# Attention pipeline of the stream step: sigmoids moved one step behind the scores, and head loads split into key/query and value parts with their own semaphores

A Trainium2 kernel in raw Bass, reviewed for correctness before it was run.

## The reference

~~~python
import jax, jax.numpy as jnp
from jax import lax
import numpy as np
D_MODEL = 1024
BATCH = 1
SEQ = 2048
DEPTH = 1
DEC_BATCH = 1
DEC_SEQ = 64
PAST_LEN = 128
CHUNK = 64
CONV_CH = 512
CONV_WIDTH = 31
N_HEADS = 8
HEAD_DIM = 64
ATTN_W = N_HEADS * HEAD_DIM
MIX_W = CONV_CH + ATTN_W
IN_COLS = 2 * CONV_CH + 3 * ATTN_W
D_FF = 4 * D_MODEL
Q_BLOCK = 128
EPS = 1e-6
kernel_name = "hymba_conformer_stickbreaking_stream_step"
def _rmsnorm(x, g):
    xf = x.astype(jnp.float32)
    y = xf * lax.rsqrt(jnp.mean(xf * xf, axis=-1, keepdims=True) + EPS)
    return (y * g.astype(jnp.float32)).astype(x.dtype)
def _layernorm(x, g, b):
    xf = x.astype(jnp.float32)
    mu = jnp.mean(xf, axis=-1, keepdims=True)
    xc = xf - mu
    y = xc * lax.rsqrt(jnp.mean(xc * xc, axis=-1, keepdims=True) + EPS)
    return (y * g.astype(jnp.float32) + b.astype(jnp.float32)).astype(x.dtype)
def _causal_dwconv(u_ext, w):
    c = w.shape[-1]
    return lax.conv_general_dilated(
        u_ext, w.reshape(CONV_WIDTH, 1, c).astype(u_ext.dtype),
        window_strides=(1,), padding='VALID',
        dimension_numbers=('NWC', 'WIO', 'NWC'), feature_group_count=c)
def _sb_block(qb, qpos, k, v, kpos):
    scale = HEAD_DIM ** -0.5
    z = jnp.einsum('bqhd,bkhd->bhqk', qb.astype(jnp.float32), k.astype(jnp.float32)) * scale
    mask = kpos[None, :] < qpos[:, None]
    log_1m_beta = jnp.where(mask, jax.nn.log_sigmoid(-z), 0.0)
    between = lax.cumsum(log_1m_beta, axis=3, reverse=True) - log_1m_beta
    a = jnp.where(mask, jnp.exp(jax.nn.log_sigmoid(z) + between), 0.0)
    return jnp.einsum('bhqk,bkhd->bqhd', a, v.astype(jnp.float32)).astype(v.dtype)
def _stick_breaking(q, k, v, q_pos, k_pos):
    b, t, h, d = q.shape
    blk = Q_BLOCK if t % Q_BLOCK == 0 else t
    nblk = t // blk
    qb = q.reshape(b, nblk, blk, h, d).transpose(1, 0, 2, 3, 4)
    pb = q_pos.reshape(nblk, blk)
    out = lax.map(lambda args: _sb_block(args[0], args[1], k, v, k_pos), (qb, pb))
    return out.transpose(1, 0, 2, 3, 4).reshape(b, t, h, d)
def _layer(x, past_conv, past_k, past_v, g_mix, w_in, w_dw, b_dw, g_cn, b_cn, w_pw,
           g_q, g_k, w_out, g_ff, w_ff1, w_ff2):
    b, t, _ = x.shape
    n_past = past_k.shape[1]
    h = _rmsnorm(x, g_mix)
    proj = h @ w_in
    a, gate, q, k, v = jnp.split(
        proj, [CONV_CH, 2 * CONV_CH, 2 * CONV_CH + ATTN_W, 2 * CONV_CH + 2 * ATTN_W], axis=-1)
    u = a * jax.nn.sigmoid(gate)
    u_ext = jnp.concatenate([past_conv.astype(u.dtype), u], axis=1)
    c = _causal_dwconv(u_ext, w_dw) + b_dw
    c = jax.nn.silu(_layernorm(c, g_cn, b_cn)) @ w_pw
    new_conv = u_ext[:, u_ext.shape[1] - (CONV_WIDTH - 1):]
    q = _rmsnorm(q.reshape(b, t, N_HEADS, HEAD_DIM), g_q)
    k = _rmsnorm(k.reshape(b, t, N_HEADS, HEAD_DIM), g_k)
    v = v.reshape(b, t, N_HEADS, HEAD_DIM)
    k_all = jnp.concatenate([past_k.astype(k.dtype), k], axis=1)
    v_all = jnp.concatenate([past_v.astype(v.dtype), v], axis=1)
    k_pos = jnp.arange(n_past + t, dtype=jnp.int32)
    q_pos = n_past + jnp.arange(t, dtype=jnp.int32)
    o = _stick_breaking(q, k_all, v_all, q_pos, k_pos)
    x = x + jnp.concatenate([c, o.reshape(b, t, ATTN_W)], axis=-1) @ w_out
    f = jax.nn.relu(_rmsnorm(x, g_ff) @ w_ff1)
    x = x + (f * f) @ w_ff2
    return x, k, v, new_conv
def setup_inputs(seed: int = 0) -> dict:
    key = jax.random.key(seed)
    ks = jax.random.split(key, 20)
    f32 = jnp.float32
    def nrm(k, shape, scale):
        return jax.random.normal(k, shape, f32) * scale
    return {
        "x_prompt": nrm(ks[0], (BATCH, SEQ, D_MODEL), 1.0),
        "x_sample": nrm(ks[1], (DEC_BATCH, DEC_SEQ, D_MODEL), 1.0),
        "cache_k": nrm(ks[2], (DEPTH, DEC_BATCH, PAST_LEN, N_HEADS, HEAD_DIM), 1.0),
        "cache_v": nrm(ks[3], (DEPTH, DEC_BATCH, PAST_LEN, N_HEADS, HEAD_DIM), 1.0),
        "state_conv": nrm(ks[4], (DEPTH, DEC_BATCH, CONV_WIDTH - 1, CONV_CH), 0.5),
        "g_mix": 1.0 + nrm(ks[5], (DEPTH, D_MODEL), 0.02),
        "w_in": nrm(ks[6], (DEPTH, D_MODEL, IN_COLS), D_MODEL ** -0.5),
        "w_dw": nrm(ks[7], (DEPTH, CONV_WIDTH, CONV_CH), CONV_WIDTH ** -0.5),
        "b_dw": nrm(ks[8], (DEPTH, CONV_CH), 0.02),
        "g_cn": 1.0 + nrm(ks[9], (DEPTH, CONV_CH), 0.02),
        "b_cn": nrm(ks[10], (DEPTH, CONV_CH), 0.02),
        "w_pw": nrm(ks[11], (DEPTH, CONV_CH, CONV_CH), CONV_CH ** -0.5),
        "g_q": 1.0 + nrm(ks[12], (DEPTH, HEAD_DIM), 0.02),
        "g_k": 1.0 + nrm(ks[13], (DEPTH, HEAD_DIM), 0.02),
        "w_out": nrm(ks[14], (DEPTH, MIX_W, D_MODEL), MIX_W ** -0.5),
        "g_ff": 1.0 + nrm(ks[15], (DEPTH, D_MODEL), 0.02),
        "w_ff1": nrm(ks[16], (DEPTH, D_MODEL, D_FF), D_MODEL ** -0.5),
        "w_ff2": nrm(ks[17], (DEPTH, D_FF, D_MODEL), D_FF ** -0.5),
    }
def reference(x_prompt, x_sample, cache_k, cache_v, state_conv, g_mix, w_in, w_dw, b_dw,
              g_cn, b_cn, w_pw, g_q, g_k, w_out, g_ff, w_ff1, w_ff2):
    assert x_sample.shape[1] <= CHUNK
    bp = x_prompt.shape[0]
    hp = x_prompt
    hs = x_sample
    kp, vp, cp, ksl, vsl, csl = [], [], [], [], [], []
    empty_kv = jnp.zeros((bp, 0, N_HEADS, HEAD_DIM), x_prompt.dtype)
    zero_conv = jnp.zeros((bp, CONV_WIDTH - 1, CONV_CH), x_prompt.dtype)
    for l in range(DEPTH):
        w = (g_mix[l], w_in[l], w_dw[l], b_dw[l], g_cn[l], b_cn[l], w_pw[l],
             g_q[l], g_k[l], w_out[l], g_ff[l], w_ff1[l], w_ff2[l])
        hp, k_new, v_new, conv_new = _layer(hp, zero_conv, empty_kv, empty_kv, *w)
        kp.append(k_new); vp.append(v_new); cp.append(conv_new)
        hs, k_new, v_new, conv_new = _layer(hs, state_conv[l], cache_k[l], cache_v[l], *w)
        ksl.append(k_new); vsl.append(v_new); csl.append(conv_new)
    return (hp, hs, jnp.stack(kp), jnp.stack(vp), jnp.stack(cp),
            jnp.stack(ksl), jnp.stack(vsl), jnp.stack(csl))
_drawn_inputs = setup_inputs
def setup_inputs(seed=0):
    import zlib
    import numpy as np
    out = dict(_drawn_inputs(seed))
    spreads = {}
    factors = {'b_dw': 3.84, 'g_cn': 6.157, 'b_cn': 6.816, 'g_q': 37.504, 'g_k': 7.89, 'g_ff': 3.448}
    for name, (base, spread) in spreads.items():
        noise = np.random.default_rng([zlib.crc32(name.encode()), seed]).standard_normal(out[name].shape)
        drawn = base * np.exp(spread * noise) if base else spread * noise
        out[name] = __import__('jax').numpy.asarray(drawn.astype(out[name].dtype))
    for name, factor in factors.items():
        out[name] = (out[name] * factor).astype(out[name].dtype)
    return out
~~~

## The kernel before

This version passed the check below.

Parts that the change does not touch are left out, as marked.

~~~python
import concourse.bass as bass
from concourse import mybir
from collections import namedtuple
from contextlib import ExitStack
F32 = mybir.dt.float32
F32R = mybir.dt.float32r
ALU = mybir.AluOpType
ACT = mybir.ActivationFunctionType
AX = mybir.AxisListType
P = 128
D = 1024
KD = D // P
SEQ, DEC, PAST = 2048, 64, 128
NH, HD = 8, 64
AW = NH * HD
CC, CW = 512, 31
CB = CC // P
HIST = CW - 1
FF = 4096
EPS = 1e-6
BANK = 512
CHUNK = 512
NC = SEQ // CHUNK
TMAX = CHUNK + DEC
SLAB = 1024
RAW = 4
RING = 8
GROUPS = 24
G_AG, G_K, G_V, G_Q, G_PW, G_OUT, G_FF = 0, 2, 3, 4, 5, 6, 8
FFE = FF // P // 4
SMP = CHUNK + HIST
CVW = SMP + DEC
SCAN, TURN, VALUES, OUTPUT = 1, 3, 4, 5
NO_LIMIT, EXCLUDED = 3e38, -1e4
def tiles(c):
    t = [(P * i, P) for i in range(CHUNK // P)]
    return t + [(CHUNK, DEC)] if c == NC - 1 else t
def splits(c):
    return [(0, TMAX // 2), (TMAX // 2, TMAX // 2)] if c == NC - 1 else [(0, CHUNK)]
def conv_pieces(c):
    return [(0, 0, CHUNK)] + ([(SMP, CHUNK, DEC)] if c == NC - 1 else [])
def passes(c):
    prompt = [[(P * i, P, CHUNK * c + P * (i + 1)) for i in (2 * p, 2 * p + 1)] for p in range(2)]
    out = [(0, prompt)]
    if c == NC - 1:
        out.append((1, [[(0, DEC, PAST + DEC)]]))
    return out
Piece = namedtuple("Piece", "head p t q0 r a0 n diag last ends m x tg v ob")
# ... lines 49 to 53 left out
def att_sequence(kind, pairs):
    seq, m, x, tg, v = [], 0, 0, 0, 0
    for head in range(round_heads(kind)):
        for p, pair in enumerate(pairs):
            parts = [(SLAB, 2 * SLAB), (0, SLAB)] if pair[0][2] > SLAB else [(0, SLAB)]
            for part, (a, b) in enumerate(parts):
                for t, (q0, r, keys) in enumerate(pair):
                    n = min(keys, b) - a
                    diag, last, ends = part == 0, part == len(parts) - 1, t == len(pair) - 1
                    seq.append(Piece(head, p, t, q0, r, a, n, diag, last, ends, m, x, tg, v, head * len(pairs) + p))
                    m += diag
                    x += not last
                    tg += len(key_groups(a, n))
                    v += ends
    return seq
def behind(k, delay, pieces, first):
    j = k - delay
    if j < 0:
        return None if first else (-1, j + pieces)
    return (0, j) if j < pieces else None
def build(nc, x_prompt, x_sample, cache_k, cache_v, state_conv, g_mix, w_in, w_dw, b_dw, g_cn, b_cn, w_pw,
# ... lines 75 to 77 left out
    with ctx:
# ... lines 79 to 143 left out
        KB, VB, QB = SEQ * 4, (SEQ // P) * P * 4, 2 * CHUNK * 4
# ... lines 145 to 156 left out
        ps = ctx.enter_context(nc.psum_tensor("ps", [P, 8, BANK], F32))
        k_d = nc.dram_tensor("k_scratch", [NH, P, SEQ], F32).ap()
        v_d = nc.dram_tensor("v_scratch", [NH, P, SEQ // P, P], F32).ap()
        q_d = nc.dram_tensor("q_scratch", [NH, P, SEQ + DEC], F32).ap()
        ks_d = nc.dram_tensor("ks_scratch", [NH, P, PAST + DEC], F32).ap()
        vs_d = nc.dram_tensor("vs_scratch", [NH, P, 2, P], F32).ap()
        def sem(name):
            return ctx.enter_context(nc.semaphore(name))
        raw_in = [sem(f"raw_in{j}") for j in range(RAW)]
        hi_done, lo_done = sem("hi_done"), sem("lo_done")
        consts, rows_in, vec_t, vec_ok, ch_start, gains_in = (sem(n) for n in (
            "consts", "rows_in", "vec_t", "vec_ok", "ch_start", "gains_in"))
        ck_in, cv_in, ck_hi, ck_lo, cv_hi, cv_lo, ckT_ps, ckT_ok, cache_out = (sem(n) for n in (
            "ck_in", "cv_in", "ck_hi", "ck_lo", "cv_hi", "cv_lo", "ckT_ps", "ckT_ok", "cache_out"))
        x_in = [sem(f"x_in{i}") for i in range(5)]
        grow_in, n_ss, n_var, n_rstd, n_xn, n_tp, n_hi, n_lo = (sem(n) for n in (
            "grow_in", "n_ss", "n_var", "n_rstd", "n_xn", "n_tp", "n_hi", "n_lo"))
        ag_ps, ag_sig, ag_u, hist_ok, taps = (sem(n) for n in ("ag_ps", "ag_sig", "ag_u", "hist_ok", "taps"))
        kvq_ps, kvq_cp, kq_sq, kq_ss, kq_var, kq_rs, kq_mul, kq_n, pk_hi, pk_lo, v_lo, kqT_ps, kqT_ok = (sem(n) for n in (
            "kvq_ps", "kvq_cp", "kq_sq", "kq_ss", "kq_var", "kq_rs", "kq_mul", "kq_n", "pk_hi", "pk_lo", "v_lo",
            "kqT_ps", "kqT_ok"))
        kn_out = [sem(f"kn_out{i}") for i in range(2)]
        vo_out = [sem(f"vo_out{i}") for i in range(2)]
        vp_out, kT_out, qT_out = sem("vp_out"), sem("kT_out"), sem("qT_out")
        sd_ok, nwt = sem("sd_ok"), sem("nwt")
        mean_ps, xc_ok, sq_ok, var_ps, var_ok, lnr_ok, yn_ok, sg_ok, cm_ok, c_hi, c_lo, cvo_ps, cvo_ok, cvo_out = (
            sem(n) for n in ("mean_ps", "xc_ok", "sq_ok", "var_ps", "var_ok", "lnr_ok", "yn_ok", "sg_ok", "cm_ok",
                             "c_hi", "c_lo", "cvo_ps", "cvo_ok", "cvo_out"))
        pw_ps, pw_hi, pw_lo, out_ps, out_add = (sem(n) for n in ("pw_ps", "pw_hi", "pw_lo", "out_ps", "out_add"))
        at_in = [sem(f"at_in{b}") for b in range(2)]
        z_ps, z_msk, s_sg, s_scan, s_a, t_ps, t_hi, t_lo, v_ps, o_cp, o_sum, o_hi, o_lo = (
            sem(n) for n in ("z_ps", "z_msk", "s_sg", "s_scan", "s_a", "t_ps", "t_hi", "t_lo", "v_ps", "o_cp", "o_sum", "o_hi", "o_lo"))
        f1_ps, f_rel, f_sq, f_hi, f_lo, f2_ps, f2_add = (sem(n) for n in (
            "f1_ps", "f_rel", "f_sq", "f_hi", "f_lo", "f2_ps", "f2_add"))
        y_out = [sem(f"y_out{i}") for i in range(5)]
        def norm_base(c, which):
            return 2 * 4 * c + which * len(tiles(c))
        def att_counts(c, kind):
            before = dict(z=0, m=0, x=0, t=0, v=0, o=0)
            for cc in range(NC):
                for k, pairs in passes(cc):
                    seq = att_sequence(k, pairs)
                    n = dict(z=len(seq), m=sum(q.diag for q in seq),
                             x=sum(not q.last for q in seq), t=sum(len(key_groups(q.a0, q.n)) for q in seq),
                             v=sum(q.ends for q in seq), o=seq[-1].ob + 1)
                    if (cc, k) == (c, kind):
                        return before, n
# ... lines 204 to 206 left out
        def att_counter(c, kind):
            before, cn = att_counts(c, kind)
            def cnt(what, n, it, rel):
                return it * cn[what] + (before[what] + rel * cn[what] + n)
            return cnt
        def turned(q):
            return q.tg + len(key_groups(q.a0, q.n))
        def aT_blocks(q, grp):
# ... lines 215 to 219 left out
        TAPS = CB * CW
        def taps_of(c, e):
            n = len(kvq_events(c))
            return range(TAPS * e // n, TAPS * (e + 1) // n)
        def evacuate(copy, sub, dst, grp, t, r, bank, done):
            w0 = grp[0][1]
            b0, n = grp[0][0], len(grp)
# ... lines 227 to 230 left out
            for q, (b, m, w, k0) in enumerate(parts):
# ... lines 232 to 234 left out
                if q == len(parts) - 1:
                    ins.then_inc(done, 1)
        def bank(k, r, x0, x1):
            return ps[0:r, 2 * (k % 2):2 * (k % 2) + 2, :].rearrange("p a b -> p (a b)")[:, x0:x1]
# ... lines 239 to 244 left out
        def _(sp):
# ... lines 246 to 302 left out
            for c in range(NC):
# ... lines 304 to 312 left out
                if c == 0:
# ... lines 314 to 318 left out
                    sp.wait_ge(cv_lo, 1)
                    sp.dma_start(vs_d[:, :, 0, :].rearrange("h p k -> p h k"), vpack[:].bitcast(F32)).then_inc(cache_out, 16)
                load_group(c, 2)
                load_group(c, 3)
                kq0 = 2 * 4 * c
                for s, (sec, i, m) in enumerate(kvq_events(c)):
# ... lines 325 to 331 left out
                    elif sec == "v":
                        sp.wait_ge(v_lo, 4 * c + i + 1)
                        dst = nv_prompt[0, 0, t0 + q0:t0 + q0 + r] if i < 4 else nv_sample[0, 0]
                        sp.dma_start(dst.rearrange("t h d -> t (h d)"), vout[0:r, i % 2, :]).then_inc(vo_out[i % 2], 16)
                        dst = (v_d[:, :, 4 * c + i, :] if i < 4 else vs_d[:, 0:r, 1, :]).rearrange("h p k -> p h k")
                        sp.dma_start(dst, vpack[0:r].bitcast(F32)).then_inc(vp_out, 16)
                        if i == 1:
                            sp.wait_ge(kqT_ok, 2 * (kq0 + nt))
                            sp.dma_start(k_d[:, :, t0:t0 + CHUNK].rearrange("h p k -> p h k"),
                                         kqT[:, :, 0:CHUNK].bitcast(F32)).then_inc(kT_out, 16)
                            if c == NC - 1:
                                sp.dma_start(ks_d[:, :, PAST:PAST + DEC].rearrange("h p k -> p h k"),
                                             kqT[:, :, CHUNK:TMAX].bitcast(F32)).then_inc(kT_out, 16)
                        if i == 2:
                            load_group(c, G_PW)
                sp.wait_ge(kqT_ok, 2 * (kq0 + 2 * nt))
                T = tl[-1][0] + tl[-1][1]
                sp.dma_start(q_d[:, :, t0:t0 + T].rearrange("h p k -> p h k"),
                             kqT[:, :, 0:T].bitcast(F32)).then_inc(qT_out, 16)
                load_group(c, G_OUT)
# ... lines 352 to 355 left out
                sp.wait_ge(kT_out, 16 * (c + 1 + (c == NC - 1)))
                sp.wait_ge(vp_out, 16 * (4 * c + nt))
                sp.wait_ge(qT_out, 16 * (c + 1))
                sp.wait_ge(cache_out, 32)
                sp.wait_ge(kvq_ps, 3 * (4 * c + nt))
                sp.wait_ge(pw_lo, CB * (c + len(conv_pieces(c))))
                for kind, pairs in passes(c):
                    cnt = att_counter(c, kind)
                    before, n = att_counts(c, kind)
                    def load_head(it, b):
                        h = 2 * it + b
                        k_b, v_b, q_b, done = a_k[b], a_v[b], a_q[b], at_in[b]
                        nk = CHUNK * (c + 1)
                        sp.dma_start(k_b[:, 0:nk].bitcast(F32), k_d[h, :, 0:nk]).then_inc(done, 16)
                        sp.dma_start(q_b[:, 0, :].bitcast(F32), q_d[h, :, t0:t0 + CHUNK]).then_inc(done, 16)
                        for p0 in (0, HD):
                            sp.dma_start(q_b[p0:p0 + HD, 1, :].bitcast(F32),
                                         q_d[h, HD - p0:P - p0, t0:t0 + CHUNK]).then_inc(done, 16)
                        sp.dma_start(v_b[:, 0:nk // P, :].bitcast(F32), v_d[h, :, 0:nk // P, :]).then_inc(done, 16)
                    def load_running():
                        done = at_in[0]
                        sp.dma_start(a_k[0][:, 0:NH * (PAST + DEC)].bitcast(F32).rearrange("p (h k) -> p h k", h=NH),
                                     ks_d.rearrange("h p k -> p h k")).then_inc(done, 16)
                        qv = [a_q[0][:, v, :].bitcast(F32).rearrange("p (h k) -> p h k", h=NH) for v in range(2)]
                        sp.dma_start(qv[0], q_d[:, :, SEQ:SEQ + DEC].rearrange("h p k -> p h k")).then_inc(done, 16)
                        for p0 in (0, HD):
                            sp.dma_start(qv[1][p0:p0 + HD],
                                         q_d[:, HD - p0:P - p0, SEQ:SEQ + DEC].rearrange("h p k -> p h k")).then_inc(done, 16)
                        for b, rows in ((0, P), (1, DEC)):
                            sp.dma_start(a_v[0][0:rows, b:2 * NH:2, :].bitcast(F32),
                                         vs_d[:, 0:rows, b, :].rearrange("h p k -> p h k")).then_inc(done, 16)
                    if kind == 0:
                        sp.wait_ge(o_lo, before["o"] + 1)
                        for b in range(2):
                            load_head(0, b)
                        with sp.Fori(1, NH // 2) as it:
                            for b in range(2):
                                sp.wait_ge(v_ps, cnt("v", (b + 1) * (n["v"] // 2), it, -1))
                                load_head(it, b)
                        slot0_free = cnt("v", n["v"] // 2, NH // 2 - 1, 0)
                    else:
                        sp.wait_ge(v_ps, slot0_free)
                        load_running()
                sp.wait_ge(o_lo, att_outputs(c) + 1)
                load_group(c, G_OUT + 1)
                load_gain(c, 1)
                load_ff1(c, 0)
                with sp.Fori(0, FFE - 1) as e:
                    load_ff2(c, e)
                    load_ff1(c, e + 1)
                load_ff2(c, FFE - 1)
                load_group(c + 1, 0)
                load_group(c + 1, 1)
                for i, (q0, r) in enumerate(tl):
                    sp.wait_ge(f2_add, 2 * (4 * c * FFE + (FFE - 1) * nt + i + 1))
                    dst = y_prompt[0, t0 + q0:t0 + q0 + r, :] if i < 4 else y_sample[0]
                    sp.dma_start(dst, resid[0:r, i, :]).then_inc(y_out[i], 16)
            for i in range(4):
# ... lines 414 to 421 left out
        def _(pool):
# ... lines 423 to 433 left out
            def norm(c, which):
                nb = norm_base(c, which)
                for i, (q0, r) in enumerate(tiles(c)):
                    pool.wait_ge(n_ss, nb + i + 1)
                    if i == 0 and nb:
                        pool.wait_ge(n_xn, nb)
                    nc.gpsimd.tensor_scalar(rstd[0:r, i:i + 1], ssum[0:r, i:i + 1], 1.0 / D, EPS,
                                            ALU.mult, ALU.add).then_inc(n_var, 1)
                    pool.wait_ge(n_var, nb + i + 1)
                    nc.gpsimd.tensor_tensor(rstd[0:r, i:i + 1], rstd[0:r, i:i + 1], neghalf[0:r, :],
                                            ALU.pow).then_inc(n_rstd, 1)
# ... lines 445 to 454 left out
            for c in range(NC):
# ... lines 456 to 462 left out
                for s, (sec, i, m) in enumerate(kvq_events(c)):
                    if m is not None:
                        u = kq0 + m
                        rr = tiles(c)[i][1]
# ... lines 467 to 476 left out
                for kind, pairs in passes(c):
                    cnt = att_counter(c, kind)
                    seq = att_sequence(kind, pairs)
                    L = len(seq)
                    def weights(k, it, rel):
                        q = seq[k]
                        v, n = beta[k % 4], q.n
                        pool.wait_ge(s_scan, cnt("z", k + 1, it, rel))
                        nc.gpsimd.tensor_tensor(v[0:q.r, 0:n - 1], v[0:q.r, 0:n - 1], stay[k % 4][0:q.r, 1:n],
                                                ALU.mult).then_inc(s_a, 1)
                    def steps(it, ks, first=False):
                        for k in ks:
                            if at_ := behind(k, SCAN, L, first):
                                weights(at_[1], it, at_[0])
                    rounds = NH // round_heads(kind)
                    steps(0, range(L), first=True)
                    if rounds > 1:
                        with pool.Fori(1, rounds) as it:
                            steps(it, range(L))
                    steps(rounds - 1, range(L, L + SCAN))
                split_lo_group(c, G_OUT + 1)
                split_lo_group(c, G_FF)
                norm(c, 1)
# ... lines 500 to 509 left out
        def _(act):
            def split_hi(c, g, j, width=SLAB, e=None):
                act.wait_ge(raw_in[j], 16 * (GROUPS * c + g + 1) + (32 * e if e is not None else 0))
                nc.scalar.copy(w_hi[g % 2][:, j, 0:width], w_raw[:, j, 0:width]).then_inc(hi_done, 1)
            def split_hi_group(c, g):
# ... lines 515 to 519 left out
            def norm(c, which):
# ... lines 521 to 527 left out
                for i, (q0, r) in enumerate(tl):
                    if which == 0:
                        act.wait_ge(x_in[i], 16 * ((c if i < 4 else 0) + 1))
                    if i == 0 and nb:
                        act.wait_ge(n_rstd, nb)
                    if i:
                        act.wait_ge(n_ss, nb + i)
                    nc.scalar.activation(ps[0:r, 6:8, :].rearrange("p a b -> p (a b)"), resid[0:r, i, :], ACT.Square,
                                         accum_out=ssum[0:r, i:i + 1]).then_inc(n_ss, 1)
# ... lines 537 to 555 left out
            for c in range(NC):
# ... lines 557 to 662 left out
                        ev = CB * c + npc * m + n
                        act.wait_ge(pw_ps, ev + 1)
                        nc.scalar.copy(mixT_hi[:, m, q0:q0 + w], ps[:, (ev - CB * c) % 4, 0:w]).then_inc(pw_hi, 1)
                if c == NC - 1:
                    act.wait_ge(cvo_out, 32)
                for kind, pairs in passes(c):
                    cnt = att_counter(c, kind)
                    seq = att_sequence(kind, pairs)
                    L = len(seq)
                    def sigmoids(k, it, first):
                        q = seq[k]
                        if q.diag:
                            act.wait_ge(z_msk, cnt("m", q.m + 1, it, 0))
                        else:
                            act.wait_ge(z_ps, cnt("z", k + 1, it, 0))
                        if old := behind(k, 4, L, first):
                            act.wait_ge(t_ps, cnt("t", turned(seq[old[1]]), it, old[0]))
                        if old := behind(k, 2, L, first):
                            act.wait_ge(s_scan, cnt("z", old[1] + 1, it, old[0]))
                        z = bank(k, q.r, 0, q.n)
                        nc.scalar.activation(stay[k % 4][0:q.r, 0:q.n], z, ACT.Sigmoid, scale=-1.0)
                        nc.scalar.activation(beta[k % 4][0:q.r, 0:q.n], z, ACT.Sigmoid).then_inc(s_sg, 1)
                    def turned_hi(k, it, rel, first):
                        q = seq[k]
                        for gi, grp in enumerate(key_groups(q.a0, q.n)):
                            act.wait_ge(t_ps, cnt("t", q.tg + gi + 1, it, rel))
                            if q.t == 0 and gi == 0 and not (first and q.v < 2):
                                act.wait_ge(v_ps, cnt("v", q.v - 1, it, rel))
                            evacuate(nc.scalar.copy, None, aT_hi, aT_blocks(q, grp), q.t, q.r,
                                     ps[:, 4 + (q.tg + gi) % 2, :], t_hi)
                    def output(k, it, rel):
                        q = seq[k]
                        if q.last and q.ends:
                            w = sum(x[1] for x in pairs[q.p])
                            act.wait_ge(v_ps, cnt("v", q.v + 1, it, rel))
                            act.wait_ge(o_lo, cnt("o", q.ob + 1, it, rel))
                            mine = q.head % 2 * HD
                            nc.scalar.copy(osb[mine:mine + HD, 0:w],
                                           ps[HD - mine:P - mine, 6 + q.ob % 2, 0:w]).then_inc(o_cp, 1)
                    def steps(it, ks, first=False):
                        for k in ks:
                            if k < L:
                                sigmoids(k, it, first)
                            if at_ := behind(k, TURN, L, first):
                                turned_hi(at_[1], it, at_[0], first)
                            if at_ := behind(k, OUTPUT, L, first):
                                output(at_[1], it, at_[0])
                    act.wait_ge(lo_done, 4 * (GROUPS * c + G_OUT + 1))
                    rounds = NH // round_heads(kind)
                    steps(0, range(L), first=True)
                    if rounds > 1:
                        with act.Fori(1, rounds) as it:
                            steps(it, range(L))
                    steps(rounds - 1, range(L, L + OUTPUT))
                split_hi_group(c, G_OUT + 1)
                act.wait_ge(out_ps, 8 * c + nt)
# ... lines 719 to 749 left out
        def _(dve):
            def norm(c, which):
# ... lines 752 to 755 left out
                for i in range(len(tl) + 1):
                    if i < len(tl):
                        q0, r = tl[i]
                        dve.wait_ge(n_rstd, nb + i + 1)
                        if i >= 2:
                            dve.wait_ge(n_tp, 2 * (nb + i - 1))
                        nc.vector.scalar_tensor_tensor(out=xn[0:r, i % 2, :], in0=resid[0:r, i, :],
                                                       scalar=rstd[0:r, i:i + 1], in1=g_row[0:r, :],
                                                       op0=ALU.mult, op1=ALU.mult).then_inc(n_xn, 1)
                    if i >= 1:
                        q0, r = tl[i - 1]
                        for hf in range(2):
                            dve.wait_ge(n_hi, 2 * (nb + i - 1) + hf + 1)
                            nc.vector.tensor_tensor(hT_lo[:, 4 * hf:4 * hf + 4, q0:q0 + r],
                                                    ps[:, 4 + hf, 0:4 * r].rearrange("p (a b) -> p a b", a=4),
# ... lines 771 to 782 left out
            for c in range(NC):
# ... lines 784 to 788 left out
                if c:
                    dve.wait_ge(taps, TAPS * c)
                    nc.vector.tensor_copy(uT[:, :, 0:HIST], uT[:, :, CHUNK:CHUNK + HIST]).then_inc(hist_ok, 1)
                dve.wait_ge(hist_ok, 2 + c)
                for m in range(CB):
# ... lines 794 to 913 left out
                for kind, pairs in passes(c):
                    cnt = att_counter(c, kind)
                    seq = att_sequence(kind, pairs)
                    L = len(seq)
                    def mask(k, it):
                        q = seq[k]
                        if q.diag:
                            dve.wait_ge(z_ps, cnt("z", k + 1, it, 0))
                            v = bank(k, q.r, q.n - q.r, q.n)
                            nc.vector.tensor_tensor(v, v, limit[0:q.r, 0:q.r], ALU.min).then_inc(z_msk, 1)
                    def products(k, it, rel):
                        q = seq[k]
                        v, r, n = stay[k % 4], q.r, q.n
                        dve.wait_ge(s_sg, cnt("z", k + 1, it, rel))
                        init = 1.0
                        if not q.diag:
                            before_ = len(pairs[q.p])
                            dve.wait_ge(s_scan, cnt("z", k - before_ + 1, it, rel))
                            init = stay[(k - before_) % 4][0:r, 0:1]
                            edge = beta[k % 4][0:r, n - 1:n]
                            nc.vector.tensor_tensor(edge, edge, init, ALU.mult)
                        nc.vector.tensor_tensor_scan(v[0:r, 0:n][:, ::-1], v[0:r, 0:n][:, ::-1],
                                                     ones[0:r, 0:1].to_broadcast([r, n]), init,
                                                     ALU.mult, ALU.mult).then_inc(s_scan, 1)
                    def turned_lo(k, it, rel):
                        q = seq[k]
                        for gi, grp in enumerate(key_groups(q.a0, q.n)):
                            dve.wait_ge(t_hi, cnt("t", q.tg + gi + 1, it, rel))
                            evacuate(nc.vector.tensor_tensor, aT_hi, aT_lo, aT_blocks(q, grp), q.t, q.r,
                                     ps[:, 4 + (q.tg + gi) % 2, :], t_lo)
                    def output(k, it, rel):
                        q = seq[k]
                        if q.last and q.ends:
                            w = sum(x[1] for x in pairs[q.p])
                            col = CHUNK if kind else pairs[q.p][0][0]
                            me = slice(q.head % 2 * HD, q.head % 2 * HD + HD)
                            blk = CB + q.head // 2 if kind else it + (CB + rel)
                            dst = mixT_hi[me, blk, col:col + w]
                            o = q.ob + 1
                            dve.wait_ge(o_cp, cnt("o", o, it, rel))
                            nc.vector.tensor_tensor(of[me, 0:w], ps[me, 6 + q.ob % 2, 0:w], osb[me, 0:w], ALU.add).then_inc(o_sum, 1)
                            dve.wait_ge(o_sum, cnt("o", o, it, rel))
                            nc.vector.tensor_copy(dst, of[me, 0:w]).then_inc(o_hi, 1)
                            dve.wait_ge(o_hi, cnt("o", o, it, rel))
                            nc.vector.tensor_tensor(mixT_lo[me, blk, col:col + w], of[me, 0:w], dst.bitcast(F32),
                                                    ALU.subtract).then_inc(o_lo, 1)
                    def steps(it, ks, first=False):
                        for k in ks:
                            if k < L:
                                mask(k, it)
                            if at_ := behind(k, SCAN, L, first):
                                products(at_[1], it, at_[0])
                            if at_ := behind(k, TURN, L, first):
                                turned_lo(at_[1], it, at_[0])
                            if at_ := behind(k, OUTPUT, L, first):
                                output(at_[1], it, at_[0])
                    rounds = NH // round_heads(kind)
                    steps(0, range(L), first=True)
                    if rounds > 1:
                        with dve.Fori(1, rounds) as it:
                            steps(it, range(L))
                    steps(rounds - 1, range(L, L + OUTPUT))
                for hf in range(2):
                    for i, (q0, r) in enumerate(tl):
                        ev = hf * nt + i
# ... lines 979 to 1008 left out
        def _(pe):
# ... lines 1010 to 1015 left out
            def norm(c, which):
                nb = norm_base(c, which)
                for i, (q0, r) in enumerate(tiles(c)):
                    pe.wait_ge(n_xn, nb + i + 1)
                    if i == 0 and which == 0 and c:
                        pe.wait_ge(f2_add, 8 * FFE * c)
# ... lines 1022 to 1046 left out
            for c in range(NC):
# ... lines 1048 to 1058 left out
                for g in range(2):
                    for j in range(4):
# ... lines 1061 to 1063 left out
                        for s, (s0, w) in enumerate(sp_):
                            ev = (4 * g + j) * ns + s
                            old = ev - 4
                            if old >= 0:
                                pe.wait_ge(ag_u, 4 * c + (old // (2 * ns)) * ns + old % ns + 1)
                            for k in range(KD):
                                ins = mm3(ps[:, ev % 4, 0:w], (wh[:, k * P:(k + 1) * P], wl[:, k * P:(k + 1) * P]),
# ... lines 1071 to 1128 left out
                for m in range(CB):
                    for n, (a, q0, w) in enumerate(conv_pieces(c)):
# ... lines 1131 to 1133 left out
                        for k in range(CB):
                            if m == 0 and n == 0:
                                pe.wait_ge(lo_done, 4 * (GROUPS * c + G_PW) + k + 1)
                            wh, wl = slab(G_PW, k)
                            ins = mm3(ps[:, ev % 4, 0:w], (wh[:, m * P:(m + 1) * P], wl[:, m * P:(m + 1) * P]),
                                      (cT_hi[:, k, a:a + w], cT_lo[:, k, a:a + w]), k == 0, k == CB - 1)
                        ins.then_inc(pw_ps, 1)
                pe.wait_ge(pw_lo, CB * (c + npc))
                if c == NC - 1:
                    pe.wait_ge(cvo_ok, 2)
                for kind, pairs in passes(c):
                    cnt = att_counter(c, kind)
                    seq = att_sequence(kind, pairs)
                    L = len(seq)
                    loads = 16 * 5
                    loaded = loads * (NH // 2) * (c + kind)
                    def scores(k, it, first):
                        q = seq[k]
                        slot, q0, k0 = (0, q.head * DEC, q.head * (PAST + DEC)) if kind else (q.head, q.q0, q.a0)
                        if k == 0 or (not kind and seq[k - 1].head != q.head):
                            pe.wait_ge(at_in[slot], it * loads + loaded + (16 * 6 if kind else loads))
                        if old := behind(k, 2, L, first):
                            pe.wait_ge(s_sg, cnt("z", old[1] + 1, it, old[0]))
                        for x in range(0, q.n, BANK):
                            w = min(BANK, q.n - x)
                            for v in range(2):
                                ins = nc.tensor.matmul(ps[0:q.r, 2 * (k % 2) + x // BANK, 0:w], a_q[slot][:, v, q0:q0 + q.r],
                                                       a_k[slot][:, k0 + x:k0 + x + w], start=v == 0, stop=v == 1)
                        ins.then_inc(z_ps, 1)
                    def turn(k, it, rel, first):
                        q = seq[k]
                        pe.wait_ge(s_a, cnt("z", k + 1, it, rel))
                        for gi, grp in enumerate(key_groups(q.a0, q.n)):
                            if not (first and q.tg + gi < 2):
                                pe.wait_ge(t_lo, cnt("t", q.tg + gi - 1, it, rel))
                            for x, (blk, w) in enumerate(grp):
                                s0 = blk * P - q.a0
                                ins = nc.tensor.transpose(ps[0:w, 4 + (q.tg + gi) % 2, x * q.r:(x + 1) * q.r],
                                                          beta[k % 4][0:q.r, s0:s0 + w], ident[0:q.r, 0:q.r])
                            ins.then_inc(t_ps, 1)
                    def values(k, it, rel, first):
                        q = seq[k]
                        if not q.ends:
                            return
                        pair = pairs[q.p]
                        slot, v0 = (0, q.head * 2) if kind else (q.head, 0)
                        pe.wait_ge(t_lo, cnt("t", turned(q), it, rel))
                        if q.diag:
                            back = -1 if not first or q.ob else 0
                            pe.wait_ge(o_lo, cnt("o", q.ob + 1 + back, it, rel))
                        blocks = [b for grp in key_groups(q.a0, q.n) for b in grp]
                        width = sum(x[1] for x in pair)
                        for blk, w in blocks:
                            c0 = P * sum(x[2] <= blk * P for x in pair)
                            (own, _w), = aT_blocks(q, [(blk, w)])
                            for v, src in enumerate((aT_hi, aT_lo)):
                                ins = nc.tensor.matmul(ps[:, 6 + q.ob % 2, c0:width], a_v[slot][0:w, v0 + blk, :],
                                                       src[0:w, own, c0:width], start=q.diag and (blk, v) == (blocks[0][0], 0),
                                                       stop=q.last and (blk, v) == (blocks[-1][0], 1))
                        ins.then_inc(v_ps, 1)
                    def steps(it, ks, first=False):
                        for k in ks:
                            if k < L:
                                scores(k, it, first)
                            if at_ := behind(k, TURN, L, first):
                                turn(at_[1], it, at_[0], first)
                            if at_ := behind(k, VALUES, L, first):
                                values(at_[1], it, at_[0], first)
                    rounds = NH // round_heads(kind)
                    steps(0, range(L), first=True)
                    if rounds > 1:
                        with pe.Fori(1, rounds) as it:
                            steps(it, range(L))
                    steps(rounds - 1, range(L, L + VALUES), first=rounds == 1)
                pe.wait_ge(o_lo, att_outputs(c) + 1)
                for hf in range(2):
                    g = G_OUT + hf
                    for i, (q0, r) in enumerate(tl):
# ... lines 1212 to 1214 left out
                        for k in range(KD):
                            if i == 0 and k % 2 == 0:
                                pe.wait_ge(lo_done, 4 * (GROUPS * c + g) + k // 2 + 1)
                            wh, wl = slab(g, k // 2)
# ... lines 1219 to 1256 left out
_INS = ["x_prompt", "x_sample", "cache_k", "cache_v", "state_conv", "g_mix", "w_in", "w_dw", "b_dw", "g_cn", "b_cn",
        "w_pw", "g_q", "g_k", "w_out", "g_ff", "w_ff1", "w_ff2"]
_OUTS = [(1, SEQ, D), (1, DEC, D), (1, 1, SEQ, NH, HD), (1, 1, SEQ, NH, HD), (1, 1, HIST, CC),
         (1, 1, DEC, NH, HD), (1, 1, DEC, NH, HD), (1, 1, HIST, CC)]
def kernel(**inputs):
# ... lines 1262 to 1266 left out
    for name in _INS:
        a = np.ascontiguousarray(inputs[name])
        arrays[f"in_{name}"] = a
        args.append(nc.dram_tensor(f"in_{name}", a.shape, mybir.dt.from_np(a.dtype), kind="ExternalInput").ap())
    for i, shape in enumerate(_OUTS):
        args.append(nc.dram_tensor(f"out_{i}", shape, F32, kind="ExternalOutput").ap())
# ... lines 1273 to 1276 left out
~~~

## The change

The attention pieces run through a hand-scheduled pipeline over PE, ACT, DVE and Pool. The sigmoids now run one step after their scores, and every later stage moves back one step, so PE can work ahead of the mask and ACT need not wait on scores issued in the same step. Head loads are split. Keys and queries are refetched once the scores of a slot are finished (`z_ps`), while values wait for the value products (`v_ps`), so the next head's keys arrive earlier. PE waits on `kq_in` before a head's scores and on `v_in` before its first value product.

~~~diff
--- before.py
+++ after.py
@@ -29,9 +29,9 @@
 G_AG, G_K, G_V, G_Q, G_PW, G_OUT, G_FF = 0, 2, 3, 4, 5, 6, 8
 FFE = FF // P // 4
 SMP = CHUNK + HIST
 CVW = SMP + DEC
-SCAN, TURN, VALUES, OUTPUT = 1, 3, 4, 5
+SIGMOIDS, SCAN, TURN, VALUES, OUTPUT = 1, 2, 4, 5, 6
 NO_LIMIT, EXCLUDED = 3e38, -1e4
 def tiles(c):
     t = [(P * i, P) for i in range(CHUNK // P)]
     return t + [(CHUNK, DEC)] if c == NC - 1 else t
@@ -182,9 +182,10 @@
         mean_ps, xc_ok, sq_ok, var_ps, var_ok, lnr_ok, yn_ok, sg_ok, cm_ok, c_hi, c_lo, cvo_ps, cvo_ok, cvo_out = (
             sem(n) for n in ("mean_ps", "xc_ok", "sq_ok", "var_ps", "var_ok", "lnr_ok", "yn_ok", "sg_ok", "cm_ok",
                              "c_hi", "c_lo", "cvo_ps", "cvo_ok", "cvo_out"))
         pw_ps, pw_hi, pw_lo, out_ps, out_add = (sem(n) for n in ("pw_ps", "pw_hi", "pw_lo", "out_ps", "out_add"))
-        at_in = [sem(f"at_in{b}") for b in range(2)]
+        kq_in = [sem(f"kq_in{b}") for b in range(2)]
+        v_in = [sem(f"v_in{b}") for b in range(2)]
         z_ps, z_msk, s_sg, s_scan, s_a, t_ps, t_hi, t_lo, v_ps, o_cp, o_sum, o_hi, o_lo = (
             sem(n) for n in ("z_ps", "z_msk", "s_sg", "s_scan", "s_a", "t_ps", "t_hi", "t_lo", "v_ps", "o_cp", "o_sum", "o_hi", "o_lo"))
         f1_ps, f_rel, f_sq, f_hi, f_lo, f2_ps, f2_add = (sem(n) for n in (
             "f1_ps", "f_rel", "f_sq", "f_hi", "f_lo", "f2_ps", "f2_add"))
@@ -361,41 +362,46 @@
                 sp.wait_ge(pw_lo, CB * (c + len(conv_pieces(c))))
                 for kind, pairs in passes(c):
                     cnt = att_counter(c, kind)
                     before, n = att_counts(c, kind)
-                    def load_head(it, b):
+                    def load_keys(it, b):
                         h = 2 * it + b
-                        k_b, v_b, q_b, done = a_k[b], a_v[b], a_q[b], at_in[b]
                         nk = CHUNK * (c + 1)
-                        sp.dma_start(k_b[:, 0:nk].bitcast(F32), k_d[h, :, 0:nk]).then_inc(done, 16)
-                        sp.dma_start(q_b[:, 0, :].bitcast(F32), q_d[h, :, t0:t0 + CHUNK]).then_inc(done, 16)
+                        sp.dma_start(a_k[b][:, 0:nk].bitcast(F32), k_d[h, :, 0:nk]).then_inc(kq_in[b], 16)
+                        sp.dma_start(a_q[b][:, 0, :].bitcast(F32), q_d[h, :, t0:t0 + CHUNK]).then_inc(kq_in[b], 16)
                         for p0 in (0, HD):
-                            sp.dma_start(q_b[p0:p0 + HD, 1, :].bitcast(F32),
-                                         q_d[h, HD - p0:P - p0, t0:t0 + CHUNK]).then_inc(done, 16)
-                        sp.dma_start(v_b[:, 0:nk // P, :].bitcast(F32), v_d[h, :, 0:nk // P, :]).then_inc(done, 16)
+                            sp.dma_start(a_q[b][p0:p0 + HD, 1, :].bitcast(F32),
+                                         q_d[h, HD - p0:P - p0, t0:t0 + CHUNK]).then_inc(kq_in[b], 16)
+                    def load_values(it, b):
+                        h = 2 * it + b
+                        nb = CB * (c + 1)
+                        sp.dma_start(a_v[b][:, 0:nb, :].bitcast(F32), v_d[h, :, 0:nb, :]).then_inc(v_in[b], 16)
                     def load_running():
-                        done = at_in[0]
                         sp.dma_start(a_k[0][:, 0:NH * (PAST + DEC)].bitcast(F32).rearrange("p (h k) -> p h k", h=NH),
-                                     ks_d.rearrange("h p k -> p h k")).then_inc(done, 16)
+                                     ks_d.rearrange("h p k -> p h k")).then_inc(kq_in[0], 16)
                         qv = [a_q[0][:, v, :].bitcast(F32).rearrange("p (h k) -> p h k", h=NH) for v in range(2)]
-                        sp.dma_start(qv[0], q_d[:, :, SEQ:SEQ + DEC].rearrange("h p k -> p h k")).then_inc(done, 16)
+                        sp.dma_start(qv[0], q_d[:, :, SEQ:SEQ + DEC].rearrange("h p k -> p h k")).then_inc(kq_in[0], 16)
                         for p0 in (0, HD):
                             sp.dma_start(qv[1][p0:p0 + HD],
-                                         q_d[:, HD - p0:P - p0, SEQ:SEQ + DEC].rearrange("h p k -> p h k")).then_inc(done, 16)
+                                         q_d[:, HD - p0:P - p0, SEQ:SEQ + DEC].rearrange("h p k -> p h k")).then_inc(kq_in[0], 16)
+                        sp.wait_ge(v_ps, slot0_used["v"])
                         for b, rows in ((0, P), (1, DEC)):
                             sp.dma_start(a_v[0][0:rows, b:2 * NH:2, :].bitcast(F32),
-                                         vs_d[:, 0:rows, b, :].rearrange("h p k -> p h k")).then_inc(done, 16)
+                                         vs_d[:, 0:rows, b, :].rearrange("h p k -> p h k")).then_inc(v_in[0], 16)
                     if kind == 0:
                         sp.wait_ge(o_lo, before["o"] + 1)
                         for b in range(2):
-                            load_head(0, b)
+                            load_keys(0, b)
+                            load_values(0, b)
                         with sp.Fori(1, NH // 2) as it:
                             for b in range(2):
+                                sp.wait_ge(z_ps, cnt("z", (b + 1) * (n["z"] // 2), it, -1))
+                                load_keys(it, b)
                                 sp.wait_ge(v_ps, cnt("v", (b + 1) * (n["v"] // 2), it, -1))
-                                load_head(it, b)
-                        slot0_free = cnt("v", n["v"] // 2, NH // 2 - 1, 0)
+                                load_values(it, b)
+                        slot0_used = {x: cnt(x, n[x] // 2, NH // 2 - 1, 0) for x in "zv"}
                     else:
-                        sp.wait_ge(v_ps, slot0_free)
+                        sp.wait_ge(z_ps, slot0_used["z"])
                         load_running()
                 sp.wait_ge(o_lo, att_outputs(c) + 1)
                 load_group(c, G_OUT + 1)
                 load_gain(c, 1)
@@ -485,10 +491,10 @@
                         nc.gpsimd.tensor_tensor(v[0:q.r, 0:n - 1], v[0:q.r, 0:n - 1], stay[k % 4][0:q.r, 1:n],
                                                 ALU.mult).then_inc(s_a, 1)
                     def steps(it, ks, first=False):
                         for k in ks:
-                            if at_ := behind(k, SCAN, L, first):
-                                weights(at_[1], it, at_[0])
+                            if who := behind(k, SCAN, L, first):
+                                weights(who[1], it, who[0])
                     rounds = NH // round_heads(kind)
                     steps(0, range(L), first=True)
                     if rounds > 1:
                         with pool.Fori(1, rounds) as it:
@@ -668,18 +674,18 @@
                 for kind, pairs in passes(c):
                     cnt = att_counter(c, kind)
                     seq = att_sequence(kind, pairs)
                     L = len(seq)
-                    def sigmoids(k, it, first):
+                    def sigmoids(k, it, rel, first):
                         q = seq[k]
                         if q.diag:
-                            act.wait_ge(z_msk, cnt("m", q.m + 1, it, 0))
+                            act.wait_ge(z_msk, cnt("m", q.m + 1, it, rel))
                         else:
-                            act.wait_ge(z_ps, cnt("z", k + 1, it, 0))
+                            act.wait_ge(z_ps, cnt("z", k + 1, it, rel))
                         if old := behind(k, 4, L, first):
-                            act.wait_ge(t_ps, cnt("t", turned(seq[old[1]]), it, old[0]))
+                            act.wait_ge(t_ps, cnt("t", turned(seq[old[1]]), it, rel + old[0]))
                         if old := behind(k, 2, L, first):
-                            act.wait_ge(s_scan, cnt("z", old[1] + 1, it, old[0]))
+                            act.wait_ge(s_scan, cnt("z", old[1] + 1, it, rel + old[0]))
                         z = bank(k, q.r, 0, q.n)
                         nc.scalar.activation(stay[k % 4][0:q.r, 0:q.n], z, ACT.Sigmoid, scale=-1.0)
                         nc.scalar.activation(beta[k % 4][0:q.r, 0:q.n], z, ACT.Sigmoid).then_inc(s_sg, 1)
                     def turned_hi(k, it, rel, first):
@@ -700,14 +706,14 @@
                             nc.scalar.copy(osb[mine:mine + HD, 0:w],
                                            ps[HD - mine:P - mine, 6 + q.ob % 2, 0:w]).then_inc(o_cp, 1)
                     def steps(it, ks, first=False):
                         for k in ks:
-                            if k < L:
-                                sigmoids(k, it, first)
-                            if at_ := behind(k, TURN, L, first):
-                                turned_hi(at_[1], it, at_[0], first)
-                            if at_ := behind(k, OUTPUT, L, first):
-                                output(at_[1], it, at_[0])
+                            if who := behind(k, SIGMOIDS, L, first):
+                                sigmoids(who[1], it, who[0], first)
+                            if who := behind(k, TURN, L, first):
+                                turned_hi(who[1], it, who[0], first)
+                            if who := behind(k, OUTPUT, L, first):
+                                output(who[1], it, who[0])
                     act.wait_ge(lo_done, 4 * (GROUPS * c + G_OUT + 1))
                     rounds = NH // round_heads(kind)
                     steps(0, range(L), first=True)
                     if rounds > 1:
@@ -960,14 +966,14 @@
                     def steps(it, ks, first=False):
                         for k in ks:
                             if k < L:
                                 mask(k, it)
-                            if at_ := behind(k, SCAN, L, first):
-                                products(at_[1], it, at_[0])
-                            if at_ := behind(k, TURN, L, first):
-                                turned_lo(at_[1], it, at_[0])
-                            if at_ := behind(k, OUTPUT, L, first):
-                                output(at_[1], it, at_[0])
+                            if who := behind(k, SCAN, L, first):
+                                products(who[1], it, who[0])
+                            if who := behind(k, TURN, L, first):
+                                turned_lo(who[1], it, who[0])
+                            if who := behind(k, OUTPUT, L, first):
+                                output(who[1], it, who[0])
                     rounds = NH // round_heads(kind)
                     steps(0, range(L), first=True)
                     if rounds > 1:
                         with dve.Fori(1, rounds) as it:
@@ -1144,15 +1150,16 @@
                 for kind, pairs in passes(c):
                     cnt = att_counter(c, kind)
                     seq = att_sequence(kind, pairs)
                     L = len(seq)
-                    loads = 16 * 5
-                    loaded = loads * (NH // 2) * (c + kind)
+                    parts = 16 * 4
+                    kq_before = parts * (NH // 2) * (c + kind)
+                    v_before = 16 * (NH // 2) * (c + kind)
                     def scores(k, it, first):
                         q = seq[k]
                         slot, q0, k0 = (0, q.head * DEC, q.head * (PAST + DEC)) if kind else (q.head, q.q0, q.a0)
                         if k == 0 or (not kind and seq[k - 1].head != q.head):
-                            pe.wait_ge(at_in[slot], it * loads + loaded + (16 * 6 if kind else loads))
+                            pe.wait_ge(kq_in[slot], it * parts + (kq_before + parts))
                         if old := behind(k, 2, L, first):
                             pe.wait_ge(s_sg, cnt("z", old[1] + 1, it, old[0]))
                         for x in range(0, q.n, BANK):
                             w = min(BANK, q.n - x)
@@ -1176,8 +1183,10 @@
                         if not q.ends:
                             return
                         pair = pairs[q.p]
                         slot, v0 = (0, q.head * 2) if kind else (q.head, 0)
+                        if q.v == 0 or (not kind and q.v == seq[-1].v // 2 + 1):
+                            pe.wait_ge(v_in[slot], it * 16 + (rel * 16 + v_before + (16 * 2 if kind else 16)))
                         pe.wait_ge(t_lo, cnt("t", turned(q), it, rel))
                         if q.diag:
                             back = -1 if not first or q.ob else 0
                             pe.wait_ge(o_lo, cnt("o", q.ob + 1 + back, it, rel))
@@ -1194,12 +1203,12 @@
                     def steps(it, ks, first=False):
                         for k in ks:
                             if k < L:
                                 scores(k, it, first)
-                            if at_ := behind(k, TURN, L, first):
-                                turn(at_[1], it, at_[0], first)
-                            if at_ := behind(k, VALUES, L, first):
-                                values(at_[1], it, at_[0], first)
+                            if who := behind(k, TURN, L, first):
+                                turn(who[1], it, who[0], first)
+                            if who := behind(k, VALUES, L, first):
+                                values(who[1], it, who[0], first)
                     rounds = NH // round_heads(kind)
                     steps(0, range(L), first=True)
                     if rounds > 1:
                         with pe.Fori(1, rounds) as it:
~~~

## The check

The check is the build for the chip, then a run in the instruction-level simulator with its race detector on. The run must end, and the outputs must be finite and agree with the reference within bounds. The ways it can end:

A. it passes
B. a data race: two accesses to the same memory (SBUF, PSUM or DRAM) that nothing orders, a PSUM bank conflict among them
C. a semaphore race: a wait that different increments can meet, or an increment or clear that is not ordered with a wait and can change what the wait sees
D. deadlock or hang: instructions wait on each other for ever, whether the build finds the cycle, the simulator stops, or the run times out
E. NaN or inf turns up in an output or on the way
F. wrong values: finite, but they differ from the reference by more than the check allows
G. a read of memory that was never written or still holds another tile's data, or an access out of bounds
H. the build refuses the kernel: no space, an operand or instruction that the hardware rules do not allow, or a check of the builder such as low-precision accumulation
I. the chip stops the program with an error

## The review, before the run

**Key and query buffers (`a_k`, `a_q`).** Only `scores` reads them, and its last matmul of each piece increments `z_ps`. SP reloads slot b after `cnt("z", (b + 1) * (n["z"] // 2), it, -1)`, when every score of that slot in the previous round is done. PE had already passed `kq_in[slot]` for that round, so the old DMA writes are ordered as well.

**`kq_in` counts.** `load_keys` issues four DMAs, adding 64. `load_running` also issues four: keys, plain queries and two swapped halves. At c=3, kind 1, `kq_before` is 64·4·4 = 1024, and PE waits for 1088, the full total. As the Trainium skill's "DMA: Bandwidth & Descriptors" page says, only the full count proves the data landed. Each wait asks for every DMA then issued, and none of a later round can fill the count early.

**`v_in` counts.** Each round adds 16 per slot; the running pass adds 32. With L=8, v runs 0..3 and `seq[-1].v // 2 + 1` is 2; with L=16, v runs 0..7 and it is 4. Both are head 1's first value group. The test follows the `q.ends` return, but the ending piece still carries that v. Delayed pieces inside `Fori` use `rel * 16`: for L=8, piece 5 runs at k=2 with rel −1 and waits for the previous round's load. This is the new line that most needed working out, and it holds.

**SP order against PE.** `load_keys(it, 1)` sits behind the v_ps half of round it−1. For L=8 that is `values(3)`, run by PE at step 0 of round it, after `scores(0)`, whose keys are already issued. The v_ps full wait needs `values(7)` at step 4, after `scores(4)`, whose slot 1 keys precede that wait. There is no cycle. L=16 has more slack.

**Pipeline order.** At step k:
- PE runs scores k, turn k−4, values k−5.
- ACT runs sigmoids k−1, turned_hi k−4, output k−6.
- DVE runs mask k, products k−2, turned_lo k−4, output k−6.

Scores k needs `s_sg` of k−2, from ACT step k−1. Sigmoids k−1 needs the mask of k−1, the scan of k−3 and the turn of k−5, all from step k−1. Turn k−4 needs Pool's weights of k−4, fed by DVE step k−2. Values k−5 needs turned_lo of k−5 from DVE step k−1. Same-step edges run PE to ACT to DVE to Pool only. In the running pass, where every piece ends, values k−5 needs output k−7, which is DVE step k−1.

**`stay` and `beta`, four deep.** The `t_ps` wait on k−4 covers PE's read and, through `s_a`, Pool's. The `s_scan` wait on k−2 covers DVE's use of `stay` as `init`. `rel + old[0]` gives the right round: sigmoids(L−1) at rel −1 yields L−5 of that same round.

**PSUM.** Banks 0–3 are rewritten after `s_sg` of k−2, which itself follows the mask on diagonal pieces. Banks 4–5 wait on `t_lo`. Banks 6–7 wait on `o_lo`. These gates are unchanged.

**Prologue and epilogue.** L is 8 or 16, so no negative index wraps beyond one round. The L + OUTPUT range drains sigmoid L−1, products L−2 and L−1, and outputs L−6 onward. Pool drains L + SCAN; PE drains L + VALUES. Delayed pieces with `first=False` have v ≥ 2, so their waits on `v_ps` are valid.

**Running pass.** `slot0_used["z"]` guards `a_k[0]` and `a_q[0]`; `slot0_used["v"]` is waited on before `a_v[0]` is written. Both are plain integers from the last prompt round. Slot 1's remaining work uses other buffers.

**Shapes and build.** `CB * (c + 1)` equals the former `nk // P`. Two extra semaphores leave the total below the 256 on the core, of which some are reserved. No dtype, operand form or arithmetic changes.

The place deserving least trust is the `v_in` condition in `values`, together with SP's alternating z_ps and v_ps waits; both close with numbers. The remaining risk lies in parts left out, such as buffer overlays.

A 90%, B 3%, C 1%, D 3%, E 0.5%, F 1%, G 0.5%, H 1%, I 0%.

Forecast: A.

## The result

The version passed the check.

## Why

The version passed, so the explanation below comes from reading the code. Only two runs are shown, the version before and the version after, and both passed. Each slip named here is derived and not run.

**Deeper delay against head reloads.** `VALUES` rose from 4 to 5, and at L=8 (chunks 0 and 1) this matters.
- Piece 3 ends slot 0's values. Its `values` now runs at PE step 0 of the next round, after `scores(0)` of that round. With delay 4 it ran at step 7 of its own round.
- Piece 7's `values` now runs at step 4 of the next round, after `scores(4)`. With delay 4 it ran at step 3.

Suppose the old combined load had been kept. In a PE step `scores` stands before `values`. PE would stop at `scores(0)` for slot 0's load, while SP waited on `v_ps` for `values(3)`, which stands later in PE's code. That is a hang.

The split removes the cycle. The wait just before each key reload is now `sp.wait_ge(z_ps, cnt("z", (b + 1) * (n["z"] // 2), it, -1))`, whose scores all lie in the previous round.

**SP's order inside a trip.** `load_keys(it, 1)` stands after the half-count `v_ps` wait and before the full-count one. The half count comes from `values(3)` at step 0, and slot 1's keys are needed at step 4. The full count comes from `values(7)`, behind `scores(4)` in the same step. Moving `load_keys(it, 1)` below the full wait would close a cycle at L=8. At L=16 `values(15)` runs at step 4 and `scores(8)` at step 8, so there is slack.

**The `v_in` count.** The wait is `it * 16 + (rel * 16 + v_before + (16 * 2 if kind else 16))`.
- The ending pieces with v=0 and v=2 are pieces 1 and 5 at L=8. At L=16 they are pieces 1 and 9, with v=0 and v=4.
- Piece 5 at L=8 runs at step 2 of the next trip with rel −1. Without `rel * 16` it would ask for slot 1's next load. SP issues that load only after `values(7)`, which stands after `values(5)` on PE, so PE would hang.

**The `kq_in` count.** Four DMAs of 16 make 64 per slot and round. Slot 0 ends the prompt rounds of chunk 3 at 1024, and the running pass asks for 1088. `load_running` adds exactly 64 to `kq_in[0]` and 32 to `v_in[0]`. No later load can fill a wait early. Each reload follows scores or values that come after that wait on PE.

**Round index in `sigmoids`.** Inside `Fori`, step 0 now handles piece L−1 with rel −1. The waits carry `rel` and `rel + old[0]`. Had rel stayed 0, ACT would wait for the scores of piece L−1 in the current round, at L=8 through their mask. PE stops earlier in that round, at `scores(1)`, which needs `s_sg` for the previous round's piece L−1. That too would hang.

**Ring buffers.** `sigmoids` of piece k overwrites the `stay` and `beta` slots of piece k−4. The `t_ps` wait covers PE's transposes and, through `s_a`, Pool's product. The `s_scan` wait on piece k−2 covers the last use of `stay` of k−4 as `init`. SIGMOIDS, SCAN, TURN, VALUES and OUTPUT all shift by one, so the distances between the later stages are unchanged.

**Running pass.** `slot0_used` holds plain integers computed in the prompt pass. The `"z"` value guards `a_k[0]` and `a_q[0]`, and the `"v"` value guards `a_v[0]` before its write.

**Not settled.** The definitions of the attention buffers, `round_heads`, `key_groups` and `aT_blocks` are left out. Whether the new schedule is faster is not shown.

## On a chip

The simulator pass does not show the speed of the new overlap, nor a run on hardware; nothing shown covers either. The Trainium skill's "PSUM — Partial Sum Buffer" page says two engines on one bank and quadrant at once raise an error with no stalling, so on a chip the unchanged `s_sg`, `t_lo` and `o_lo` gates must still keep PE's rewrites of a bank apart from ACT's and DVE's accesses to it under real timing.

## The review in hindsight

The forecast was right. The deciding step was "SP order against PE", which placed `values(3)` at step 0 and `values(7)` at step 4 of the next round. It then checked that the keys for `scores(0)` and `scores(4)` are issued before SP waits for those values. The `v_in` paragraph worked out piece 5 with rel −1, another place where a hang was one term away.

The review could have gone one step further. With delay 5, the old combined load would deadlock at L=8, so with this step order and two slots, splitting keys from values is a condition for the deeper pipeline and more than an early fetch.

One sentence is loose: "Delayed pieces with `first=False` have v ≥ 2" holds for `turned_hi` in the drain. Inside `Fori`, pieces with v 0 and 1 also run with `first=False`. Their wait `cnt("v", q.v - 1, it, rel)` then reaches back to the previous round's counts, which is valid. The conclusion stands.

## What to carry to other kernels

When a hand-written pipeline gains a stage of delay, recompute for the shortest round which consumers now fall into the next round, and whether they stand behind the wait for that round's reload. A reload gated on the late consumer may need splitting, so that each buffer's reload waits for its own last reader and not for another buffer's later one. For every delayed wait inside a loop, check that the round offset enters the count. For a wait on DMAs, check also that the count equals the full total of that semaphore's DMAs up to the load needed and that no later load can fill the wait early, since only the full increment of a DMA shows that its data landed.
